# Layer norm reworked: variance from the mean of squares, with squares and their PSUM sums interleaved into the out-projection and combine loops

A Trainium2 kernel in raw Bass, reviewed for correctness before it was run.

## The reference

~~~python
import math
import jax, jax.numpy as jnp
from jax import lax
import numpy as np
D_MODEL = 1024
BATCH = 1
SEQ = 128
DEPTH = 2
DEC_BATCH = 1
DEC_SEQ = 256
PAST_LEN = 128
GRID_W = 64
N_HEADS = 4
DK = D_MODEL // 8
DV = D_MODEL // 4
DK_TOT = N_HEADS * DK
DV_TOT = N_HEADS * DV
GATE_RANK = 16
GATE_TAU = 16.0
CHUNK = 64
N_GLA = (DEPTH + 1) // 2
N_MLSTM = DEPTH // 2
GLA_IN = 2 * DK_TOT + 2 * DV_TOT + 2 * GATE_RANK
MLSTM_IN = 2 * DK_TOT + 2 * DV_TOT + 4 * N_HEADS
N_GROUPS = 4
EXPERTS_PER_GROUP = 8
N_EXPERTS = N_GROUPS * EXPERTS_PER_GROUP
D_EXPERT = D_MODEL // 4
TOP_K_IN_GROUP = 2
DN_ALPHA = (2.0 * DEPTH) ** 0.25
DN_BETA = (8.0 * DEPTH) ** -0.25
LN_EPS = 1e-5
kernel_name = "hybrid_gla_mlstm_hmoe_diffusion_step"
F32 = jnp.float32
def _layernorm(x, g, b):
    xf = x.astype(F32)
    mu = jnp.mean(xf, -1, keepdims=True)
    var = jnp.mean(jnp.square(xf - mu), -1, keepdims=True)
    return ((xf - mu) * lax.rsqrt(var + LN_EPS) * g + b).astype(x.dtype)
def _to_heads(a, d):
    B, T, _ = a.shape
    return a.reshape(B, T, N_HEADS, d).transpose(0, 2, 1, 3).astype(F32)
def _flip(a):
    return jnp.flip(a, axis=2)
def _head_norm(o, g):
    mu = jnp.mean(o, -1, keepdims=True)
    var = jnp.mean(jnp.square(o - mu), -1, keepdims=True)
    o = (o - mu) * lax.rsqrt(var + LN_EPS)
    B, H, T, _ = o.shape
    return o.transpose(0, 2, 1, 3).reshape(B, T, H * DV) * g
def _grid_posemb(T):
    rows = T // GRID_W
    r, cidx = jnp.meshgrid(jnp.arange(rows), jnp.arange(GRID_W), indexing="ij")
    nf = D_MODEL // 4
    freqs = jnp.exp(-math.log(10000.0) * jnp.arange(nf, dtype=F32) / nf)
    def emb(p):
        a = p.reshape(-1).astype(F32)[:, None] * freqs
        return jnp.concatenate([jnp.sin(a), jnp.cos(a)], -1)
    return jnp.concatenate([emb(r), emb(cidx)], -1)
def _gla_chunked(q, k, v, g, S0):
    B, H, T, _ = q.shape
    N = T // CHUNK
    q = q.reshape(B, H, N, CHUNK, DK)
    k = k.reshape(B, H, N, CHUNK, DK)
    v = v.reshape(B, H, N, CHUNK, DV)
    b = jnp.cumsum(g.reshape(B, H, N, CHUNK, DK), axis=3)
    b_last = b[:, :, :, -1]
    b_ref = b[:, :, :, CHUNK // 2:CHUNK // 2 + 1]
    mask = jnp.tril(jnp.ones((CHUNK, CHUNK), dtype=bool))
    a = jnp.einsum("bhncd,bhnsd->bhncs", q * jnp.exp(b - b_ref), k * jnp.exp(b_ref - b))
    a = jnp.where(mask, a, 0.0)
    o_intra = jnp.einsum("bhncs,bhnse->bhnce", a, v)
    d_state = jnp.einsum("bhncd,bhnce->bhnde", k * jnp.exp(b_last[:, :, :, None] - b), v)
    decay = jnp.exp(b_last)
    def step(S, inp):
        d, u = inp
        return d[..., None] * S + u, S
    S_f, S_starts = lax.scan(step, S0, (jnp.moveaxis(decay, 2, 0), jnp.moveaxis(d_state, 2, 0)))
    S_starts = jnp.moveaxis(S_starts, 0, 2)
    o_inter = jnp.einsum("bhncd,bhnde->bhnce", q * jnp.exp(b), S_starts)
    return (o_intra + o_inter).reshape(B, H, T, DV), S_f
def _mlstm_chunked(q, k, v, i_pre, log_f, C0, n0, m0):
    B, H, T, _ = q.shape
    N = T // CHUNK
    q = q.reshape(B, H, N, CHUNK, DK)
    k = k.reshape(B, H, N, CHUNK, DK)
    v = v.reshape(B, H, N, CHUNK, DV)
    i_pre = i_pre.reshape(B, H, N, CHUNK)
    b = jnp.cumsum(log_f.reshape(B, H, N, CHUNK), axis=-1)
    b_last = b[..., -1]
    mask = jnp.tril(jnp.ones((CHUNK, CHUNK), dtype=bool))
    d_log = jnp.where(mask, b[..., :, None] - b[..., None, :] + i_pre[..., None, :], -jnp.inf)
    a = b_last[..., None] - b + i_pre
    m_loc = jnp.max(a, -1)
    kw = k * jnp.exp(a - m_loc[..., None])[..., None]
    kv_loc = jnp.einsum("bhncd,bhnce->bhnde", kw, v)
    k_loc = jnp.sum(kw, axis=3)
    def step(carry, inp):
        C, n, m = carry
        bl, ml, kvl, kl = inp
        m_new = jnp.maximum(bl + m, ml)
        s_old = jnp.exp(bl + m - m_new)
        s_loc = jnp.exp(ml - m_new)
        C_new = s_old[..., None, None] * C + s_loc[..., None, None] * kvl
        n_new = s_old[..., None] * n + s_loc[..., None] * kl
        return (C_new, n_new, m_new), (C, n, m)
    mv = lambda t: jnp.moveaxis(t, 2, 0)
    (C_f, n_f, m_f), (C_s, n_s, m_s) = lax.scan(
        step, (C0, n0, m0), (mv(b_last), mv(m_loc), mv(kv_loc), mv(k_loc)))
    C_s = jnp.moveaxis(C_s, 0, 2)
    n_s = jnp.moveaxis(n_s, 0, 2)
    m_s = jnp.moveaxis(m_s, 0, 2)
    l_inter = b + m_s[..., None]
    m_i = jnp.maximum(l_inter, jnp.max(d_log, -1))
    s = jnp.einsum("bhncd,bhnsd->bhncs", q, k) * jnp.exp(d_log - m_i[..., None])
    e_inter = jnp.exp(l_inter - m_i)
    num = jnp.einsum("bhncs,bhnse->bhnce", s, v) + e_inter[..., None] * jnp.einsum("bhncd,bhnde->bhnce", q, C_s)
    den = jnp.sum(s, -1) + e_inter * jnp.einsum("bhncd,bhnd->bhnc", q, n_s)
    h = num / jnp.maximum(jnp.abs(den), jnp.exp(-m_i))[..., None]
    return h.reshape(B, H, T, DV), C_f, n_f, m_f
def _gla_mixer(h, w_in, w_gate, b_gate, norm_g, w_out, S0_f, S0_b):
    B, T, _ = h.shape
    p = h @ w_in
    q, k, v, r, glr = jnp.split(p, [DK_TOT, 2 * DK_TOT, 2 * DK_TOT + DV_TOT, 2 * DK_TOT + 2 * DV_TOT], axis=-1)
    glr = glr.reshape(B, T, 2, GATE_RANK)
    g = jax.nn.log_sigmoid((jnp.einsum("btzr,zrk->btzk", glr, w_gate) + b_gate).astype(F32)) / GATE_TAU
    g_f = _to_heads(g[:, :, 0], DK)
    g_b = _to_heads(g[:, :, 1], DK)
    qh = _to_heads(q, DK) * (DK ** -0.5)
    kh = _to_heads(k, DK)
    vh = _to_heads(v, DV)
    o_f, S_f = _gla_chunked(qh, kh, vh, g_f, S0_f.astype(F32))
    o_b, S_b = _gla_chunked(_flip(qh), _flip(kh), _flip(vh), _flip(g_b), S0_b.astype(F32))
    o = _head_norm(o_f + _flip(o_b), norm_g) * jax.nn.silu(r.astype(F32))
    return o.astype(h.dtype) @ w_out, S_f, S_b
def _mlstm_mixer(h, w_in, b_gates, norm_g, w_out, C0_f, n0_f, m0_f, C0_b, n0_b, m0_b):
    B, T, _ = h.shape
    p = h @ w_in
    q, k, v, og, gt = jnp.split(p, [DK_TOT, 2 * DK_TOT, 2 * DK_TOT + DV_TOT, 2 * DK_TOT + 2 * DV_TOT], axis=-1)
    gt = (gt.reshape(B, T, 4, N_HEADS).astype(F32) + b_gates).transpose(2, 0, 3, 1)
    i_f, f_f, i_b, f_b = gt[0], gt[1], gt[2], gt[3]
    qh = _to_heads(q, DK) * (DK ** -0.5)
    kh = _to_heads(k, DK)
    vh = _to_heads(v, DV)
    h_f, C_f, n_f, m_f = _mlstm_chunked(qh, kh, vh, i_f, jax.nn.log_sigmoid(f_f),
                                        C0_f.astype(F32), n0_f.astype(F32), m0_f.astype(F32))
    h_b, C_b, n_b, m_b = _mlstm_chunked(_flip(qh), _flip(kh), _flip(vh), _flip(i_b), _flip(jax.nn.log_sigmoid(f_b)),
                                        C0_b.astype(F32), n0_b.astype(F32), m0_b.astype(F32))
    o = _head_norm(h_f + _flip(h_b), norm_g) * jax.nn.sigmoid(og.astype(F32))
    return o.astype(h.dtype) @ w_out, (C_f, n_f, m_f), (C_b, n_b, m_b)
def _hier_moe(h, w_group, b_group, w_expert, b_expert, w_gate, w_up, w_down):
    B, T, D = h.shape
    hf = h.reshape(B * T, D)
    glog = (hf @ w_group + b_group).astype(F32)
    gprob = jax.nn.softmax(glog, -1)
    gsel = jnp.argmax(glog, -1)
    gw = jnp.take_along_axis(gprob, gsel[:, None], 1)[:, 0]
    elog = (hf @ w_expert + b_expert).astype(F32).reshape(-1, N_GROUPS, EXPERTS_PER_GROUP)
    elog_sel = jnp.take_along_axis(elog, gsel[:, None, None], 1)[:, 0]
    top_p, top_i = lax.top_k(jax.nn.softmax(elog_sel, -1), TOP_K_IN_GROUP)
    top_p = top_p / jnp.sum(top_p, -1, keepdims=True)
    eid = gsel[:, None] * EXPERTS_PER_GROUP + top_i
    comb = jnp.sum(jax.nn.one_hot(eid, N_EXPERTS, dtype=F32) * (gw[:, None] * top_p)[..., None], axis=1)
    a = jnp.einsum("nd,edf->nef", hf, w_gate)
    u = jnp.einsum("nd,edf->nef", hf, w_up)
    hid = jax.nn.silu(a) * u * comb[..., None].astype(h.dtype)
    return jnp.einsum("nef,efd->nd", hid, w_down).reshape(B, T, D)
def _modulation(cvec, w, b):
    return (jax.nn.silu(cvec) @ w + b).reshape(cvec.shape[0], 6, D_MODEL)
def setup_inputs(seed: int = 0) -> dict:
    key = jax.random.key(seed)
    ks = jax.random.split(key, 32)
    nrm = lambda k, shape, s: jax.random.normal(k, shape, F32) * s
    gla_w_in = nrm(ks[8], (N_GLA, D_MODEL, GLA_IN), D_MODEL ** -0.5)
    gla_w_in = gla_w_in.at[:, :, 2 * DK_TOT:2 * DK_TOT + DV_TOT].multiply(DN_BETA)
    mlstm_w_in = nrm(ks[13], (N_MLSTM, D_MODEL, MLSTM_IN), D_MODEL ** -0.5)
    mlstm_w_in = mlstm_w_in.at[:, :, 2 * DK_TOT:2 * DK_TOT + DV_TOT].multiply(DN_BETA)
    f_base = jnp.linspace(3.0, 6.0, N_HEADS, dtype=F32)
    gate_base = jnp.zeros((4, N_HEADS), F32).at[1].set(f_base).at[3].set(f_base)
    return {
        "x_prompt": nrm(ks[0], (BATCH, SEQ, D_MODEL), 1.0),
        "x_sample": nrm(ks[1], (DEC_BATCH, DEC_SEQ, D_MODEL), 1.0),
        "state_gla_S": nrm(ks[2], (DEC_BATCH, N_GLA, 2, N_HEADS, DK, DV), 0.5),
        "state_mlstm_C": nrm(ks[3], (DEC_BATCH, N_MLSTM, 2, N_HEADS, DK, DV), 0.5),
        "state_mlstm_n": nrm(ks[4], (DEC_BATCH, N_MLSTM, 2, N_HEADS, DK), 0.5),
        "state_mlstm_m": nrm(ks[5], (DEC_BATCH, N_MLSTM, 2, N_HEADS), 1.0),
        "c": nrm(ks[6], (DEC_BATCH, D_MODEL), 1.0),
        "c_ctx": nrm(ks[7], (D_MODEL,), 1.0),
        "gla_w_in": gla_w_in,
        "gla_w_gate": nrm(ks[9], (N_GLA, 2, GATE_RANK, DK_TOT), GATE_RANK ** -0.5),
        "gla_b_gate": nrm(ks[10], (N_GLA, 2, DK_TOT), 0.1),
        "gla_norm_g": 1.0 + nrm(ks[11], (N_GLA, DV_TOT), 0.02),
        "gla_w_out": nrm(ks[12], (N_GLA, DV_TOT, D_MODEL), DV_TOT ** -0.5 * DN_BETA),
        "mlstm_w_in": mlstm_w_in,
        "mlstm_b_gates": gate_base + nrm(ks[14], (N_MLSTM, 4, N_HEADS), 0.1),
        "mlstm_norm_g": 1.0 + nrm(ks[15], (N_MLSTM, DV_TOT), 0.02),
        "mlstm_w_out": nrm(ks[16], (N_MLSTM, DV_TOT, D_MODEL), DV_TOT ** -0.5 * DN_BETA),
        "adaln_w": nrm(ks[17], (DEPTH, D_MODEL, 6 * D_MODEL), 0.5 * D_MODEL ** -0.5),
        "adaln_b": nrm(ks[18], (DEPTH, 6 * D_MODEL), 0.02),
        "ln_g": 1.0 + nrm(ks[19], (DEPTH, 2, D_MODEL), 0.02),
        "ln_b": nrm(ks[20], (DEPTH, 2, D_MODEL), 0.02),
        "moe_w_group": nrm(ks[21], (DEPTH, D_MODEL, N_GROUPS), D_MODEL ** -0.5),
        "moe_b_group": nrm(ks[22], (DEPTH, N_GROUPS), 0.01),
        "moe_w_expert": nrm(ks[23], (DEPTH, D_MODEL, N_EXPERTS), D_MODEL ** -0.5),
        "moe_b_expert": nrm(ks[24], (DEPTH, N_EXPERTS), 0.01),
        "moe_w_gate": nrm(ks[25], (DEPTH, N_EXPERTS, D_MODEL, D_EXPERT), D_MODEL ** -0.5),
        "moe_w_up": nrm(ks[26], (DEPTH, N_EXPERTS, D_MODEL, D_EXPERT), D_MODEL ** -0.5),
        "moe_w_down": nrm(ks[27], (DEPTH, N_EXPERTS, D_EXPERT, D_MODEL), D_EXPERT ** -0.5 * DN_BETA),
    }
def reference(x_prompt, x_sample, state_gla_S, state_mlstm_C, state_mlstm_n, state_mlstm_m, c, c_ctx,
              gla_w_in, gla_w_gate, gla_b_gate, gla_norm_g, gla_w_out,
              mlstm_w_in, mlstm_b_gates, mlstm_norm_g, mlstm_w_out,
              adaln_w, adaln_b, ln_g, ln_b,
              moe_w_group, moe_b_group, moe_w_expert, moe_b_expert, moe_w_gate, moe_w_up, moe_w_down):
    Bc = x_prompt.shape[0]
    x_ctx = x_prompt
    x_lat = x_sample + _grid_posemb(x_sample.shape[1]).astype(x_sample.dtype)[None]
    gla_states, ml_C, ml_n, ml_m = [], [], [], []
    for l in range(DEPTH):
        s = l // 2
        mod_c = _modulation(c_ctx[None], adaln_w[l], adaln_b[l])[:, None]
        mod_l = _modulation(c, adaln_w[l], adaln_b[l])[:, None]
        h_c = x_ctx * (1.0 + mod_c[:, :, 1]) + mod_c[:, :, 0]
        h_l = x_lat * (1.0 + mod_l[:, :, 1]) + mod_l[:, :, 0]
        if l % 2 == 0:
            z = jnp.zeros((Bc, N_HEADS, DK, DV), F32)
            y_c, S_f, S_b = _gla_mixer(h_c, gla_w_in[s], gla_w_gate[s], gla_b_gate[s], gla_norm_g[s], gla_w_out[s], z, z)
            y_l, _, _ = _gla_mixer(h_l, gla_w_in[s], gla_w_gate[s], gla_b_gate[s], gla_norm_g[s], gla_w_out[s],
                                   state_gla_S[:, s, 0], state_gla_S[:, s, 1])
            gla_states.append(jnp.stack([S_f, S_b], 1))
        else:
            zC = jnp.zeros((Bc, N_HEADS, DK, DV), F32)
            zn = jnp.zeros((Bc, N_HEADS, DK), F32)
            zm = jnp.zeros((Bc, N_HEADS), F32)
            y_c, st_f, st_b = _mlstm_mixer(h_c, mlstm_w_in[s], mlstm_b_gates[s], mlstm_norm_g[s], mlstm_w_out[s],
                                           zC, zn, zm, zC, zn, zm)
            y_l, _, _ = _mlstm_mixer(h_l, mlstm_w_in[s], mlstm_b_gates[s], mlstm_norm_g[s], mlstm_w_out[s],
                                     state_mlstm_C[:, s, 0], state_mlstm_n[:, s, 0], state_mlstm_m[:, s, 0],
                                     state_mlstm_C[:, s, 1], state_mlstm_n[:, s, 1], state_mlstm_m[:, s, 1])
            ml_C.append(jnp.stack([st_f[0], st_b[0]], 1))
            ml_n.append(jnp.stack([st_f[1], st_b[1]], 1))
            ml_m.append(jnp.stack([st_f[2], st_b[2]], 1))
        x_ctx = _layernorm(DN_ALPHA * x_ctx + mod_c[:, :, 2] * y_c, ln_g[l, 0], ln_b[l, 0])
        x_lat = _layernorm(DN_ALPHA * x_lat + mod_l[:, :, 2] * y_l, ln_g[l, 0], ln_b[l, 0])
        h_c = x_ctx * (1.0 + mod_c[:, :, 4]) + mod_c[:, :, 3]
        h_l = x_lat * (1.0 + mod_l[:, :, 4]) + mod_l[:, :, 3]
        moe_args = (moe_w_group[l], moe_b_group[l], moe_w_expert[l], moe_b_expert[l],
                    moe_w_gate[l], moe_w_up[l], moe_w_down[l])
        x_ctx = _layernorm(DN_ALPHA * x_ctx + mod_c[:, :, 5] * _hier_moe(h_c, *moe_args), ln_g[l, 1], ln_b[l, 1])
        x_lat = _layernorm(DN_ALPHA * x_lat + mod_l[:, :, 5] * _hier_moe(h_l, *moe_args), ln_g[l, 1], ln_b[l, 1])
    dt = x_prompt.dtype
    new_gla_S = jnp.stack(gla_states, 1).astype(dt)
    new_mlstm_C = jnp.stack(ml_C, 1).astype(dt)
    new_mlstm_n = jnp.stack(ml_n, 1).astype(dt)
    new_mlstm_m = jnp.stack(ml_m, 1).astype(dt)
    return (x_ctx, x_lat, new_gla_S, new_mlstm_C, new_mlstm_n, new_mlstm_m)
_drawn_inputs = setup_inputs
def setup_inputs(seed=0):
    import zlib
    import numpy as np
    out = dict(_drawn_inputs(seed))
    spreads = {}
    factors = {'state_gla_S': 8.0,
     'state_mlstm_C': 5.97,
     'state_mlstm_n': 8.0,
     'state_mlstm_m': 8.0,
     'gla_norm_g': 30.366,
     'mlstm_norm_g': 51.872,
     'moe_b_group': 35.703,
     'moe_b_expert': 43.125}
    for name, (base, spread) in spreads.items():
        noise = np.random.default_rng([zlib.crc32(name.encode()), seed]).standard_normal(out[name].shape)
        drawn = base * np.exp(spread * noise) if base else spread * noise
        out[name] = __import__('jax').numpy.asarray(drawn.astype(out[name].dtype))
    for name, factor in factors.items():
        out[name] = (out[name] * factor).astype(out[name].dtype)
    return out
~~~

## The kernel before

This version passed the check below.

Parts that the change does not touch are left out, as marked.

~~~python
from contextlib import ExitStack
import numpy as np
import concourse.bass as bass
from concourse import mybir
F32 = mybir.dt.float32
BF16 = mybir.dt.bfloat16
I32 = mybir.dt.int32
ALU = mybir.AluOpType
ACT = mybir.ActivationFunctionType
AX = mybir.AxisListType.X
P = 128
D = 1024
KD = D // P
DEPTH = 2
N_CTX, N_LAT = 128, 256
N = N_CTX + N_LAT
NT = N // P
GRID_W = 64
H = 4
DK, DV = 128, 256
MV = DV // P
RANK = 16
TAU = 16.0
CH = 64
NCH = N // CH
NGRP, EPG = 4, 8
NE = NGRP * EPG
DE = 256
FE = DE // P
EPS = 1e-5
ALPHA = (2.0 * DEPTH) ** 0.25
CAP = 96
NS = 2 * N
NSP = NS + CAP
MAXJ = (NS - 1) // CAP
SC = NS // P
G = 2
PIECE = 2048
MODW = PIECE // KD
BIG = 3.0e38
STREAMS = ((0, 0, N_CTX), (1, N_CTX, N))
G_MOD, G_HEAD, G_OUT, G_EXP = (8, 0), H, 2, NE
LAYER_AT = (0, G_MOD[0] + G_HEAD + G_OUT + G_EXP)
N_GROUPS = (LAYER_AT[1], LAYER_AT[1] + G_HEAD + G_OUT + G_EXP)
HEAD_AT = (G_MOD[0], LAYER_AT[1])
M2 = 3
N_M2 = M2 * NE // 2
AFTER = ((0, 3), (1, 0), (1, 3))
OUT_W = (256, 128, 128)
OUT_CHUNKS = [(j, c) for j in range(3) for c in range(OUT_W[j] // P)]
OUT_BANK = {2: 6, 3: 7, 4: 2}
N_STATES = 10
CHAIN = {(1, 0): (2, 3, 4, 5), (1, 1): (5, 4, 3, 2), (0, 0): (0, 1), (0, 1): (1, 0)}
def chain_steps(dirs):
    out = []
    for s in range(4):
        for lat, d in CHAIN:
            if d in dirs and s < len(CHAIN[lat, d]):
                out.append((lat, d, s, CHAIN[lat, d][s], (not lat) or s < 3))
    return out
def state_places(l):
    past, out = {}, []
    for dirs in (((0, 1),) if l == 0 else ((0,), (1,))):
        for lat, d, s, n, more in chain_steps(dirs):
            if more:
                out.append((6 + n % 2, past.get(n % 2)))
                past[n % 2] = len(out) - 1
    return out
def is_neg(v):
    return isinstance(v, int) and v < 0
def backbone_step(nc, A, O):
    ctx = ExitStack()
    with ctx:
        def sb(name, shape, dt=F32):
            return ctx.enter_context(nc.sbuf_tensor(name, shape, dt))
        def sem(name):
            return ctx.enter_context(nc.semaphore(name))
        bank = [ctx.enter_context(nc.psum_tensor(f"bank{i}", [P, 512], F32)) for i in range(8)]
        ring = sb("ring", [P, G, 3, PIECE])
        xT = sb("xT", [P, KD, N])
        hT = sb("hT", [P, KD, N])
        modrow = hT[0:2, 0:4, :].rearrange("p a b -> p (a b)")[:, 0:G * 2 * MODW].rearrange("p (a b) -> p a b", a=G)
        m0acc = hT[:, 4:8, :].rearrange("p a b -> p (a b)")[:, 0:G * 2 * MODW].rearrange("p (a b c) -> p a b c", a=G, b=2)
        mod_banks = (bank[2], bank[5])
        zT = sb("zT", [P, KD, N])
        st0 = sb("st0", [P, 2 * H, DV])
        n0 = sb("n0", [P, 2 * H])
# ... lines 88 to 102 left out
        ident = sb("ident", [P, P])
        ones_d = sb("ones_d", [P, P])
        ones_v = sb("ones_v", [P, P])
        ones = sb("ones", [P, P])
# ... lines 107 to 113 left out
        ramp = sb("ramp", [P, EPG])
        epst = sb("epst", [P, 1])
        onet = sb("onet", [P, 1])
        jcap = sb("jcap", [1, MAXJ, NE])
        eidx = sb("eidx", [1, MAXJ, NE])
        REGION = 22656
        region = sb("region", [P, REGION])
        taken = {"mix": 0, "moe": 0}
        def part(stage, *dims):
# ... lines 123 to 128 left out
                v = v.rearrange("p (a b) -> p a b", a=dims[0])
            if len(dims) == 3:
                v = v.rearrange("p (a b c) -> p a b c", a=dims[0], b=dims[1])
            if len(dims) == 4:
                v = v.rearrange("p (a b c d) -> p a b c d", a=dims[0], b=dims[1], c=dims[2])
            return v
        oT = part("mix", KD, N)
        wgt = oT[:, :, 0:P]
        early = oT.rearrange("p a b -> p (a b)")
        slot_i = early[:, 0:NS].bitcast(I32)
        posc = early[:, NS:NS + KD // 2 * GRID_W].rearrange("p (a b) -> p a b", b=GRID_W)
        posr = early[:, NS + KD // 2 * GRID_W:NS + KD // 2 * (GRID_W + N_LAT // GRID_W)].rearrange("p (a b) -> p a b", a=KD // 2)
        qT = part("mix", 2, N)
        kT = part("mix", 2, N)
        vt = part("mix", 2, NT, DV)
        rT = part("mix", 2, MV, N)
        ktok = part("mix", 2, NT, P)
        am = sb("am", [P, 2, N])
        st = part("mix", 4, 2, DV)
        wgate = st.rearrange("p a b c -> p (a b c)")[0:2 * RANK, 0:2 * H * DK].rearrange("p (a b) -> p a b", a=2)
        sfin = part("mix", 2, 2, DV)
        num = part("mix", MV, N)
        nsq = part("mix", MV, N)
        rs = part("mix", N)
        base_e = taken["mix"]
        ea = part("mix", 2 * H, N)
        eb = part("mix", 2 * H, N)
        ed = part("mix", 2 * H, N)
        ec = zT
        dec = sb("dec", [P, 2 * H, NCH])
        taken["mix"] = base_e
        graw = part("mix", 4, N)
        rows = [part("mix", 2, N) for _ in range(7)]
        lf, bcum, urow, wrow, einr, mir, ulr = rows
        dtmp, rden = graw[:, 0, :], graw[:, 1, :]
        expd, emt = graw[:, 2:4, :], bcum
        einb = lf
        qe = part("mix", 2, N)
        nb = part("mix", 2, 2, P)
        nb0 = part("mix", P)
        mst = sb("mst", [H, 2, 2, 5])
        decr = sb("decr", [H, 2, NCH])
        cols = sb("cols", [P, 12, H])
        nfin = sb("nfin", [P, 2 * H])
        mfin = sb("mfin", [H, 2])
        xg = part("moe", KD, NSP)
        yg = part("moe", KD, NSP)
        htok = part("moe", NT, D)
        cw = part("moe", SC, N)
        ysl = region[:, 0:SC * D].rearrange("p (a b) -> p a b", a=SC)
        sel = region[:, KD * NSP:KD * NSP + NT * NS].rearrange("p (a b) -> p a b", a=NT)
        pw = zT[:, 0:6, :].rearrange("p a b -> p (a b)").rearrange("p (a b) -> p a b", a=NT)
        htw = hT[:, 0:2, :].rearrange("p a b -> p (a b)")
        m2w = zT[:, :, :].rearrange("p a b -> p (a b)").rearrange("p (m k n) -> p m k n", m=M2, k=KD)
        m2acc = hT[:, 0:2, :].rearrange("p a b -> p (a b)").rearrange("p (m s n) -> p m s n", m=M2, s=2)
        sg = part("moe", 2, FE, CAP)
        hid = part("moe", 2, FE, CAP)
        lgt = part("moe", NT, NGRP + NE)
        R = {n: sb("r_" + n, [P, NT]) for n in ("gmax", "gpm", "gsum", "gw", "m1", "m2", "pm", "dd", "den", "w1", "w2", "s1", "s2")}
# ... lines 188 to 199 left out
        offi = sb("offi", [1, NE], I32)
        xrow = [hT[0:1, 2 + i, 0:MAXJ * NE].rearrange("p (a b) -> p a b", a=MAXJ) for i in range(4)]
        xone = hT[0:1, 6, 0:MAXJ * NE]
        xlist = sb("xlist", [1, 2 * MAXJ + 1])
        xlisti = sb("xlisti", [1, 2 * MAXJ + 1], I32)
        S = {n: sem(n) for n in (
            "small_in", "c_in", "x_in", "state_in", "consts", "silu_c", "m0_acc", "m0_step", "m0_used", "mod_sb", "m2_acc", "m2_step", "m2_used", "z_norm", "y_ready", "mod_ready", "h_ready",
            "pj_ready", "pj_free", "gates_in", "logit_sb", "gate_sp", "gate_d", "e_ready",
            "scaled", "kt_ready", "kt_sb", "sc_ready", "am_ready", "num_ready", "num_sb", "ds_ready",
            "state_ready", "mean_ready", "cent", "sq_ready", "var_ready", "std_ready", "o_ready", "den_free", "num_cp",
            "fin_state", "yscaled", "z_ready", "lmean", "lcent", "lsq", "lvar", "lstd",
            "rt_ready", "rt_done", "gexp_in", "gexp", "assign", "ranks", "slots", "lists", "pw_ready", "xg_ready",
            "cw_ready", "gu_ready", "sg_ready", "hid_ready", "dn_ready", "ya_done", "yd_done", "ysl_ready",
# ... lines 213 to 218 left out
        X = [{n: sem(f"x{n}{l}") for n in ("land", "gu", "sg", "hid", "dn", "ya", "yd")} for l in range(DEPTH)]
        SMALL = [(modb[:, :, :], A["modb"]), (lng[:, :, :], A["lng"]), (lnb[:, :, :], A["lnb"]),
# ... lines 221 to 223 left out
        N_SMALL = 16 * len(SMALL)
        N_CONST = 18
        PJ_HEAD = 2 + NT + MV
        N_PJ_L0 = 1 + 2 * H + H * PJ_HEAD + KD + 2 * NT + 2 * KD + SC + 2 * SC + KD
        PJ_END = [[1 + 2 * H + PJ_HEAD * (h + 1) for h in range(H)],
# ... lines 229 to 296 left out
        def _(pool):
# ... lines 298 to 302 left out
            ready = lambda ins: ins.then_inc(S["consts"], 1)
            ready(pool.memset(ones_d[:, :], 1.0 / D))
            ready(pool.memset(ones_v[:, :], 1.0 / DV))
            ready(pool.memset(ones[:, :], 1.0))
            ready(pool.memset(onesb[:, :], 1.0))
            ready(pool.memset(epst[:, :], EPS))
            ready(pool.memset(onet[:, :], 1.0))
            own(pool.memset(wgate[:, :, :], 0.0))
# ... lines 311 to 352 left out
            for l in range(DEPTH):
# ... lines 354 to 358 left out
                if l == 0:
                    pool.wait_ge(S["cw_ready"], 1)
                    mod_chunks(0)
                    with pool.Fori(1, NE // G) as i:
                        mod_chunks(i)
                    pool.wait_ge(S["z_ready"], 2 * KD)
                    own(pool.memset(wgt, 0.0))
                    for y in range(4):
# ... lines 367 to 374 left out
        def _(pe):
            n_pj = [0]
            def pj():
                n = n_pj[0]
                n_pj[0] += 1
                if n >= 2:
                    pe.wait_ge(S["pj_free"], n - 1)
                return bank[n % 2]
            read_pieces = []
            def mm(out, lhsT, rhs, start, stop):
                ins = pe.matmul(out, lhsT, rhs, start=start, stop=stop, skip_group_check=True)
                if read_pieces and start and not stop:
                    ins.then_inc(used[read_pieces.pop()], 1)
                return ins
            n_ds = [0]
            def piece(l, g, j):
                gg = LAYER_AT[l] + g
                pe.wait_ge(landed[gg % G][j], 16 * (gg // G + 1))
                return ring[:, gg % G, j, :]
            def modulation():
                def rows(i, u):
# ... lines 396 to 432 left out
            def project_half(l, h, i):
                if h >= H:
                    return
                n = i // 2
                j = (0, 0, 1, 1, 1, 2, 2)[n]
# ... lines 438 to 442 left out
                for k in range(i % 2 * KD // 2, (i % 2 + 1) * KD // 2):
                    if j == 1:
                        t = n - 2
                        ins = mm(b[:, 0:DV], hT[:, k, t * P:(t + 1) * P], w[:, k, :], k == 0, k == KD - 1)
                    else:
                        c = n if n < 2 else n - 5
                        ins = mm(b[:, 0:N], w[:, k, c * P:(c + 1) * P], hT[:, k, :], k == 0, k == KD - 1)
                if i % 2 == 1:
                    ins.then_inc(S["pj_ready"], 1)
# ... lines 452 to 456 left out
            def head_mean(l, h):
                n = l * H + h
                pe.wait_ge(S["num_sb"], n + 1)
                for m in range(MV):
                    ins = mm(bank[4][:, 0:N], ones_v[:, :], num[:, m, :], m == 0, m == MV - 1)
                ins.then_inc(S["mean_ready"], 1)
            def head_var(l, h):
# ... lines 464 to 601 left out
            def out_products(l, c, heads):
# ... lines 603 to 608 left out
                    else:
                        out_banks[c] = pj()
                for k in range(MV * heads[0], MV * heads[-1] + MV):
                    ins = mm(out_banks[c][:, 0:N], w[:, k, at * P:(at + 1) * P], oT[:, k, :], k == 0, k == KD - 1)
                return ins
            def finish_heads(l):
                begun = 0
                pe.wait_ge(S["o_ready"], (l + 1) * H - 1)
                pe.wait_ge(S["state_ready"], N_STATES * H * (l + 1))
                for step in ((head_mean, 1, head_var, 2) if l == 0 else (2, head_mean, 1, head_var, 2)):
                    if isinstance(step, int):
                        for _ in range(step):
                            out_products(l, begun, list(range(H - 1)))
                            begun += 1
                    else:
                        step(l, H - 1)
                return begun
            def out_projection(l, begun):
                pe.wait_ge(S["o_ready"], (l + 1) * H)
                for c in range(KD):
                    j, at = OUT_CHUNKS[c % len(OUT_CHUNKS)]
                    out_products(l, c, [H - 1] if c < begun else list(range(H))).then_inc(S["pj_ready"], 1)
                    if c >= 1:
                        norm_mean(2 * l, c - 1)
                    if at == OUT_W[j] // P - 1:
                        read_pieces.append(j)
            def norm_mean(x, k):
                pe.wait_ge(S["z_ready"], x * KD + k + 1)
                return mm(bank[4][:, 0:N], ones_d[:, :], zT[:, k, :], k == 0, k == KD - 1)
            def layer_norm(x):
                norm_mean(x, KD - 1).then_inc(S["lmean"], 1)
                for k in range(KD):
                    pe.wait_ge(S["lsq"], x * KD + k + 1)
                    ins = mm(bank[5][:, 0:N], ones_d[:, :], hT[:, k, :], k == 0, k == KD - 1)
                ins.then_inc(S["lvar"], 1)
            def route(l):
                w = NGRP + NE
                for t in range(NT):
                    c = slice(t * w, (t + 1) * w)
                    mm(bank[4][:, c], ones[0:1, :], brt[0:1, l, :], True, False)
                    for k in range(KD):
                        pe.wait_ge(S["h_ready"], (2 * l + 1) * KD + k + 1)
                        ins = mm(bank[4][:, c], hT[:, k, t * P:(t + 1) * P], wrt[:, l, k, :], False, k == KD - 1)
                ins.then_inc(S["rt_ready"], 1)
                for t in range(NT):
                    for q in range(2):
                        b = pj()
                        for k in range(4):
                            ins = pe.transpose(b[:, k * P:(k + 1) * P], hT[:, 4 * q + k, t * P:(t + 1) * P], ident[:, :])
                        ins.then_inc(S["pj_ready"], 1)
                pe.wait_ge(S["assign"], l + 1)
                for t in range(NT):
                    for s in range(t + 1):
                        mm(bank[5][:, t * NE:(t + 1) * NE], (trib if s == t else onesb)[:, :], mb[:, s, :], s == 0, s == t)
                for s in range(NT):
                    ins = mm(bank[5][:, NT * NE:(NT + 1) * NE], onesb[:, :], mb[:, s, :], s == 0, s == NT - 1)
                ins.then_inc(S["ranks"], 1)
            def gather(l):
                for q in range(2):
# ... lines 668 to 679 left out
            def gate_up(l, u, off, out, sig, turn=None):
                for j in range(2):
# ... lines 682 to 688 left out
                    if j == 0 and sig is None:
                        ins.then_inc(used[0], 1)
                return ins
            def down(u, hb, b0, b1):
                w = ring[:, u, 2, :].rearrange("p (k n) -> p k n", k=FE)
                for k in range(KD):
                    o = (b0 if k < 4 else b1)[:, (k % 4) * CAP:(k % 4 + 1) * CAP]
                    for f in range(FE):
                        ins = mm(o, w[:, f, k * P:(k + 1) * P], hid[:, hb, f, :], f == 0, f == FE - 1)
                return ins
            def experts(l):
                g0 = HEAD_AT[l] + G_HEAD + G_OUT
                e0 = l * NE
                def slots_of(e):
                    return [pe.value_load(offi[0:1, bass.ds(e + u, 1)], min_val=0, max_val=NS) for u in range(G)]
                def up_step(e, u, turn, off):
                    if not (isinstance(e, int) and e0 + e < 2):
                        pe.wait_ge(S["hid_ready"], e + (e0 - 1))
                    ins = gate_up(l, u, off, bank[2 + u], None, turn * 16 + 16 * (g0 // G + 1))
                    ins.then_inc(S["gu_ready"], 1)
                    return ins
                def down_step(e, u, turn):
                    pe.wait_ge(landed[u][2], turn * 16 + 16 * (g0 // G + 1))
# ... lines 712 to 743 left out
                        pe.wait_ge(X[l]["hid"], i + 1)
                        down(0, 0, bank[4], bank[5]).then_inc(X[l]["dn"], 1)
                        pe.wait_ge(X[l]["ya"], i + 1)
                        pe.wait_ge(X[l]["yd"], i + 1)
            def combine(l):
                pe.wait_ge(S["ya_done"], (l + 1) * NE)
                pe.wait_ge(S["yd_done"], (l + 1) * NE)
                pe.wait_ge(S["cw_ready"], l + 1)
                if l == 0:
                    pe.wait_ge(S["mod_ready"], 2)
                for c in range(SC):
                    for q in range(2):
                        b = pj()
                        for k in range(4):
                            ins = pe.transpose(b[:, k * P:(k + 1) * P], yg[:, 4 * q + k, c * P:(c + 1) * P], ident[:, :])
                        ins.then_inc(S["pj_ready"], 1)
                pe.wait_ge(S["ysl_ready"], l + 1)
                for k in range(KD):
                    b = pj()
                    for c in range(SC):
                        ins = mm(b[:, 0:N], ysl[:, c, k * P:(k + 1) * P], cw[:, c, :], c == 0, c == SC - 1)
                    ins.then_inc(S["pj_ready"], 1)
                    if k >= 1:
                        norm_mean(2 * l + 1, k - 1)
            pe.wait_ge(S["silu_c"], 1)
            for l in range(DEPTH):
                if l == 0:
                    modulation()
                    pe.wait_ge(S["small_in"], N_SMALL)
                    b = pj()
                    for k in range(KD):
                        pe.wait_ge(S["h_ready"], k + 1)
                        ins = mm(b[0:2 * RANK, 0:N], wglr[:, k, :], hT[:, k, :], k == 0, k == KD - 1)
                    ins.then_inc(S["pj_ready"], 1)
                    pe.wait_ge(S["gates_in"], 1)
                    pe.wait_ge(S["wgate_in"], 32)
                    for d in range(2):
                        for h in range(H):
                            b = pj()
                            mm(b[:, 0:N], wgate[:, d, h * DK:(h + 1) * DK], num[0:2 * RANK, 0, :], True, True)\
                                .then_inc(S["pj_ready"], 1)
                else:
                    pe.wait_ge(S["wgt_in"], 64)
                    b = pj()
                    for k in range(KD):
                        pe.wait_ge(S["h_ready"], 2 * l * KD + k + 1)
                        ins = mm(b[:, 0:N], wgt[:, k, :], hT[:, k, :], k == 0, k == KD - 1)
                    ins.then_inc(S["pj_ready"], 1)
                for n in range(PJ_HEAD):
# ... lines 793 to 818 left out
        def _(act):
# ... lines 820 to 830 left out
            def pj():
                n_pj[0] += 1
                act.wait_ge(S["pj_ready"], n_pj[0])
                return bank[(n_pj[0] - 1) % 2]
            def free(ins):
                ins.then_inc(S["pj_free"], 1)
            def project(l, h, n):
                if h >= H:
                    return
                b = h % 2
                if h >= 2 and n == 0:
# ... lines 842 to 852 left out
            def head_square(l, h):
                act.wait_ge(S["cent"], l * H + h + 1)
                f(nsq[:, :, :], num[:, :, :], ACT.Square).then_inc(S["sq_ready"], 1)
            def head_std(l, h):
                act.wait_ge(S["var_ready"], l * H + h + 1)
                if l * H + h >= 1:
                    act.wait_ge(S["o_ready"], l * H + h)
                f(rs, bank[4][:, 0:N], ACT.Sqrt, bias=epst[:, 0:1]).then_inc(S["std_ready"], 1)
            def attend_gla(h):
                for d in range(2):
# ... lines 863 to 876 left out
                for m in range(MV):
                    ins = f(num[:, m, :], bank[2 + m][:, 0:N], ACT.Copy)
                ins.then_inc(S["num_sb"], 1)
            def take_sums(h, d):
# ... lines 881 to 883 left out
                for m in range(MV):
                    ins = f((num, nsq)[d][:, m, :], bank[2 + m][:, 0:N], ACT.Copy)
                ins.then_inc(S["num_cp"], 1)
            def attend_mlstm(h):
# ... lines 888 to 896 left out
                for d in range(2):
                    e = 2 * h + d
                    if e >= 2:
                        act.wait_ge(S["am_ready"], 2 * H + e - 1)
                    o = pj()
                    for t in range(NT):
                        ins = f(expd[:, d, t * P:(t + 1) * P], o[:, t * P:(t + 1) * P], ACT.Exp, scale=-1.0,
                                bias=cols[:, d * NT + t, h:h + 1])
                    free(ins)
                    if e >= 2:
                        act.wait_ge(S["am_ready"], 2 * H + e - 1)
                    free(f(einb[:, d, :], pj()[:, 0:N], ACT.Copy))
                    if e >= 2:
                        act.wait_ge(S["den_free"], e - 1)
                    free(f(emt[:, d, :], pj()[:, 0:N], ACT.Copy))
                project(1, h + 1, 0)
                if h >= 1:
                    head_square(1, h - 1)
                    head_std(1, h - 1)
                for n in range(1, PJ_HEAD):
                    if n == 3:
                        take_sums(h, 0)
                    project(1, h + 1, n)
                take_sums(h, 1)
            def normalise(x):
                for k in range(KD):
                    act.wait_ge(S["lcent"], x * KD + k + 1)
                    f(hT[:, k, :], zT[:, k, :], ACT.Square).then_inc(S["lsq"], 1)
                act.wait_ge(S["lvar"], x + 1)
                f(rs, bank[5][:, 0:N], ACT.Sqrt, bias=epst[:, 0:1]).then_inc(S["lstd"], 1)
                for k in range(KD):
                    act.wait_ge(S["z_norm"], x * KD + k + 1)
                    if x < len(AFTER):
                        for c, a, z in STREAMS:
                            ins = f(hT[:, k, a:z], zT[:, k, a:z], ACT.Identity, scale=cg[:, k, c:c + 1], bias=cb[:, k, c:c + 1])
                        ins.then_inc(S["h_ready"], 1)
                    else:
                        f(xT[:, k, :], zT[:, k, :], ACT.Identity, scale=lng[:, x, k:k + 1], bias=lnb[:, x, k:k + 1])\
                            .then_inc(S["y_ready"], 1)
            def scaled_by_gate(l, x, p):
                act.wait_ge(S["mod_ready"], 2 if x == 1 else l + 1)
                for k in range(KD):
                    b = pj()
                    if x % 2 == 0 and k in OUT_BANK:
                        b = bank[OUT_BANK[k]]
                    for s, a, z in STREAMS:
                        ins = f(zT[:, k, a:z], b[:, a:z], ACT.Copy, scale=mod[:, l, p * KD + k, s:s + 1])
                    ins.then_inc(S["pj_free"], 1)
                    act.wait_ge(S["pj_free"], n_pj[0])
                    act.sem_inc(S["yscaled"], 1)
            for l in range(DEPTH):
                if l == 0:
                    with act.Fori(0, G_MOD[0] // G) as i:
                        for u in range(G):
                            act.wait_ge(used[0], i * G + (u + 1))
                            f(modrow[:, u, :], mod_banks[u][0:2, :], ACT.Copy).then_inc(S["mod_sb"], 1)
                if l == 0:
                    act.wait_ge(S["small_in"], N_SMALL)
                    act.wait_ge(S["consts"], N_CONST)
                    free(f(num[0:2 * RANK, 0, :], pj()[0:2 * RANK, 0:N], ACT.Copy))
                    act.wait_ge(S["pj_free"], n_pj[0])
                    act.sem_inc(S["gates_in"], 1)
                    for i in range(2 * H):
                        free(f(ea[:, i, :], pj()[:, 0:N], ACT.Identity, bias=bgate[:, i:i + 1]))
                    act.wait_ge(S["pj_free"], n_pj[0])
                    act.sem_inc(S["logit_sb"], 1)
                    own(f(eb, ea, ACT.Abs))
                    own(f(eb, eb, ACT.Exp, scale=-1.0))
                    f(eb, eb, ACT.Ln, bias=onet[:, 0:1]).then_inc(S["gate_sp"], 1)
                    for n in range(PJ_HEAD - MV):
                        project(l, 0, n)
                    act.wait_ge(S["gate_d"], 1)
                    f(ec[:, :, :], ea, ACT.Exp, scale=-1.0 / TAU).then_inc(S["e_ready"], 1)
                    f(eb, eb, ACT.Exp, scale=-1.0 / TAU).then_inc(S["e_ready"], 1)
                    f(ed, ed, ACT.Exp, scale=1.0 / TAU).then_inc(S["e_ready"], 1)
# ... lines 972 to 975 left out
                else:
# ... lines 977 to 983 left out
                    own(f(mir[0:H], mir[0:H], ACT.Exp, scale=-1.0))
                    f(mir[0:H], mir[0:H], ACT.Ln, bias=onet[0:H, 0:1]).then_inc(S["exp_out"], 1)
                    for n in range(PJ_HEAD):
                        project(l, 0, n)
# ... lines 988 to 1061 left out
        def _(dve):
# ... lines 1063 to 1067 left out
            def behind(ins):
                steps[0] += 1
                return ins.then_inc(S["dve_step"], 1)
            def catch_up():
                dve.wait_ge(S["dve_step"], steps[0])
# ... lines 1073 to 1087 left out
                        if k == 0:
                            ins = dve.tensor_scalar(acc, w, c, None, ALU.mult)
                        else:
                            ins = dve.scalar_tensor_tensor(out=acc, in0=w, scalar=c, in1=acc, op0=ALU.mult, op1=ALU.add)
                    ins.then_inc(S["m2_step" if k < KD - 1 else "m2_acc"], 1)
            def modulate(l, p):
                for k in range(KD):
                    for s, a, z in STREAMS:
                        ins = dve.tensor_scalar(hT[:, k, a:z], xT[:, k, a:z], mod[:, l, (p + 1) * KD + k, s:s + 1],
                                                mod[:, l, p * KD + k, s:s + 1], ALU.mult, ALU.add)
                    ins.then_inc(S["h_ready"], 1)
            def residual(x):
                if x < len(AFTER):
                    l, p = AFTER[x]
                    scale, shift = (mod[:, l, i * KD:(i + 1) * KD, :] for i in (p + 1, p))
                    behind(dve.tensor_tensor(cg[:, :, :], scale, lng[:, x, :].unsqueeze(2).broadcast_to([P, KD, 2]), ALU.mult))
                    own(dve.tensor_tensor(cb[:, :, :], scale, lnb[:, x, :].unsqueeze(2).broadcast_to([P, KD, 2]), ALU.mult))
                    own(dve.tensor_tensor(cb[:, :, :], cb[:, :, :], shift, ALU.add))
                for k in range(KD):
                    dve.wait_ge(S["yscaled"], x * KD + k + 1)
                    dve.scalar_tensor_tensor(out=zT[:, k, :], in0=xT[:, k, :], scalar=ALPHA, in1=zT[:, k, :],
                                             op0=ALU.mult, op1=ALU.add).then_inc(S["z_ready"], 1)
            def normalise(x):
                dve.wait_ge(S["lmean"], x + 1)
                for k in range(KD):
                    dve.tensor_tensor(zT[:, k, :], zT[:, k, :], bank[4][:, 0:N], ALU.subtract).then_inc(S["lcent"], 1)
                dve.wait_ge(S["lstd"], x + 1)
                own(dve.reciprocal(rs, rs))
                for k in range(KD):
                    dve.tensor_tensor(zT[:, k, :], zT[:, k, :], rs, ALU.mult).then_inc(S["z_norm"], 1)
                if x < len(AFTER):
                    dve.wait_ge(S["z_norm"], (x + 1) * KD)
                    for k in range(KD):
                        behind(dve.tensor_scalar(xT[:, k, :], zT[:, k, :], lng[:, x, k:k + 1], lnb[:, x, k:k + 1], ALU.mult, ALU.add))
                    catch_up()
            def states(l, h, dirs, n_ds, between):
                step = 0
                for lat, d, s, n, more in chain_steps(dirs):
                    if not more:
                        continue
                    if s != step:
                        between(step)
                        step = s
                    i = n_ds[0]
                    n_ds[0] += 1
                    dve.wait_ge(S["ds_ready"], i + 1)
                    last = not lat and s == 1
                    new = sfin[:, h % 2, d, :] if last else st[:, 2 * lat + d, (s + 1) % 2, :]
                    old = (st0[:, d * H + h, :] if lat else None) if s == 0 else st[:, 2 * lat + d, s % 2, :]
                    bk, _ = state_places(l)[i - N_STATES * (l * H + h)]
                    up = bank[bk][:, 0:DV]
                    dc = dec[:, d * H + h, n:n + 1] if l == 0 else \
                        dec[:, :, :].rearrange("p a b -> p (a b)")[:, (h * 2 + d) * NCH + n:(h * 2 + d) * NCH + n + 1]
                    if last and l * H + h >= 2:
# ... lines 1142 to 1159 left out
            def head_norm(l, h):
# ... lines 1161 to 1164 left out
                for m in range(MV):
                    ins = dve.tensor_tensor(num[:, m, :], num[:, m, :], bank[4][:, 0:N], ALU.subtract)
                ins.then_inc(S["cent"], 1)
            def head_scale(l, h):
                b = h % 2
                dve.wait_ge(S["cent"], l * H + h + 1)
                dve.wait_ge(S["std_ready"], l * H + h + 1)
                own(dve.reciprocal(rs, rs))
                for m in range(MV):
                    behind(dve.scalar_tensor_tensor(out=num[:, m, :], in0=num[:, m, :], scalar=hng[:, l, 2 * h + m:2 * h + m + 1],
                                                    in1=rs, op0=ALU.mult, op1=ALU.mult))
                catch_up()
                for m in range(MV):
                    ins = dve.tensor_tensor(oT[:, 2 * h + m, :], num[:, m, :], rT[:, b, m, :], ALU.mult)
                ins.then_inc(S["o_ready"], 1)
            def mod_piece(i, u):
# ... lines 1181 to 1210 left out
            for l in range(DEPTH):
# ... lines 1212 to 1215 left out
                if l == 0:
                    dve.wait_ge(S["gate_sp"], 1)
                    own(dve.scalar_tensor_tensor(out=ea, in0=ea, scalar=0.0, in1=eb, op0=ALU.min, op1=ALU.subtract))
                    for d in range(2):
                        for h in range(H):
# ... lines 1221 to 1224 left out
                    for d in range(2):
                        v = [e[:, d * H:(d + 1) * H, :].rearrange("p a (n c) -> p (a n) c", c=CH) for e in (ea, eb, ed)]
                        ref, last = (CH // 2, CH - 1) if d == 0 else (CH - 1 - CH // 2, 0)
                        for dst, at in ((v[0], ref), (v[1], last)):
                            ins = behind(dve.tensor_tensor(dst, v[2], v[2][:, :, at:at + 1].broadcast_to([P, H * NCH, CH]), ALU.subtract))
                    catch_up()
                    dve.sem_inc(S["gate_d"], 1)
                else:
# ... lines 1233 to 1236 left out
                    g2 = graw[0:H].rearrange("p (d y) n -> p d y n", y=2)
                    own(dve.scalar_tensor_tensor(out=lf[0:H], in0=g2[:, :, 1, :], scalar=0.0, in1=mir[0:H], op0=ALU.min, op1=ALU.subtract))
                    for d in range(2):
                        r = slice(None) if d == 0 else slice(None, None, -1)
                        behind(dve.tensor_tensor_scan(bcum[0:H, d, r], keep[0:H, :], lf[0:H, d, r], 0.0, ALU.mult, ALU.add))
                    catch_up()
                    own(dve.tensor_tensor(urow[0:H], g2[:, :, 0, :], bcum[0:H], ALU.subtract))
                    for d in range(2):
                        r = slice(None) if d == 0 else slice(None, None, -1)
# ... lines 1246 to 1249 left out
                    for lat, d, s, n, more in chain_steps((0, 1)):
# ... lines 1251 to 1254 left out
                        behind(dve.tensor_tensor(mst[:, lat, d, s + 1:s + 2], wrow[0:H, d, last:last + 1], bcum[0:H, d, last:last + 1], ALU.add))
                        behind(dve.tensor_scalar(einr[0:H, d, c], wrow[0:H, d, c], m, -1.0, ALU.subtract, ALU.mult))
                        behind(dve.tensor_scalar(ulr[0:H, d, c], urow[0:H, d, c], wrow[0:H, d, last:last + 1], None, ALU.subtract))
                        behind(dve.tensor_scalar(decr[:, d, n:n + 1], wrow[0:H, d, last:last + 1], m, -1.0, ALU.subtract, ALU.mult))
                        catch_up()
                    behind(dve.tensor_copy(mfin[:, :], mst[:, 0, :, 2]))
# ... lines 1261 to 1282 left out
                for h in range(H):
# ... lines 1284 to 1302 left out
                    else:
# ... lines 1304 to 1317 left out
                        for d in range(2):
# ... lines 1319 to 1331 left out
                            dve.wait_ge(S["num_cp"], e + 1)
                            dst = (num, nsq)[d]
                            own(dve.tensor_tensor(dst[:, :, :], dst[:, :, :], rden.unsqueeze(1).broadcast_to([P, MV, N]), ALU.mult))
                            if d == 1:
                                own(dve.tensor_tensor(num[:, :, :], num[:, :, :], nsq[:, :, :], ALU.add))
                                dve.sem_inc(S["num_sb"], 1)
                        dve.sem_inc(S["fin_state"], 1)
# ... lines 1339 to 1356 left out
                first(goh[:, :, :], gl, R["gmax"][:, :], R["gpm"][:, :], NGRP)
                own(dve.tensor_tensor(gsc[:, :, :], gl, R["gmax"][:, :].unsqueeze(2).broadcast_to([P, NT, NGRP]), ALU.subtract))
                dve.sem_inc(S["gexp_in"], 1)
                for t in range(NT):
# ... lines 1361 to 1478 left out
def kernel(x_prompt, x_sample, state_gla_S, state_mlstm_C, state_mlstm_n, state_mlstm_m, c, c_ctx,
# ... lines 1480 to 1544 left out
    A = {n: nc.dram_tensor("in_" + n, a.shape, mybir.dt.from_np(a.dtype), kind="ExternalInput").ap() for n, a in ins.items()}
    O = {n: nc.dram_tensor("out_" + n, s, F32, kind="ExternalOutput").ap() for n, s in outs.items()}
# ... lines 1547 to 1552 left out
~~~

## The change

The change takes the centring pass off the layer-norm critical path. ScalarE squares each residual chunk as soon as `z_ready` reports it, and TensorE accumulates the squares in bank 5 alongside the means in bank 4 while the output projection or the combine is still running. VectorE then forms the variance as E[z²] − mean², ScalarE takes the square root, and VectorE applies `z*rs - mu*rs`. The mean is kept in `num[:, 0, :]`, which is idle at that point.

~~~diff
--- before.py
+++ after.py
@@ -149,8 +149,9 @@
         sfin = part("mix", 2, 2, DV)
         num = part("mix", MV, N)
         nsq = part("mix", MV, N)
         rs = part("mix", N)
+        mu = num[:, 0, :]
         base_e = taken["mix"]
         ea = part("mix", 2 * H, N)
         eb = part("mix", 2 * H, N)
         ed = part("mix", 2 * H, N)
@@ -629,19 +630,22 @@
                     j, at = OUT_CHUNKS[c % len(OUT_CHUNKS)]
                     out_products(l, c, [H - 1] if c < begun else list(range(H))).then_inc(S["pj_ready"], 1)
                     if c >= 1:
                         norm_mean(2 * l, c - 1)
+                    if c >= 2:
+                        norm_square(2 * l, c - 2)
                     if at == OUT_W[j] // P - 1:
                         read_pieces.append(j)
             def norm_mean(x, k):
                 pe.wait_ge(S["z_ready"], x * KD + k + 1)
                 return mm(bank[4][:, 0:N], ones_d[:, :], zT[:, k, :], k == 0, k == KD - 1)
+            def norm_square(x, k):
+                pe.wait_ge(S["lsq"], x * KD + k + 1)
+                return mm(bank[5][:, 0:N], ones_d[:, :], hT[:, k, :], k == 0, k == KD - 1)
             def layer_norm(x):
                 norm_mean(x, KD - 1).then_inc(S["lmean"], 1)
-                for k in range(KD):
-                    pe.wait_ge(S["lsq"], x * KD + k + 1)
-                    ins = mm(bank[5][:, 0:N], ones_d[:, :], hT[:, k, :], k == 0, k == KD - 1)
-                ins.then_inc(S["lvar"], 1)
+                norm_square(x, KD - 2)
+                norm_square(x, KD - 1).then_inc(S["lvar"], 1)
             def route(l):
                 w = NGRP + NE
                 for t in range(NT):
                     c = slice(t * w, (t + 1) * w)
@@ -764,8 +768,10 @@
                         ins = mm(b[:, 0:N], ysl[:, c, k * P:(k + 1) * P], cw[:, c, :], c == 0, c == SC - 1)
                     ins.then_inc(S["pj_ready"], 1)
                     if k >= 1:
                         norm_mean(2 * l + 1, k - 1)
+                    if k >= 2:
+                        norm_square(2 * l + 1, k - 2)
             pe.wait_ge(S["silu_c"], 1)
             for l in range(DEPTH):
                 if l == 0:
                     modulation()
@@ -917,14 +923,14 @@
                     if n == 3:
                         take_sums(h, 0)
                     project(1, h + 1, n)
                 take_sums(h, 1)
+            def square(x, k):
+                act.wait_ge(S["z_ready"], x * KD + k + 1)
+                f(hT[:, k, :], zT[:, k, :], ACT.Square).then_inc(S["lsq"], 1)
             def normalise(x):
-                for k in range(KD):
-                    act.wait_ge(S["lcent"], x * KD + k + 1)
-                    f(hT[:, k, :], zT[:, k, :], ACT.Square).then_inc(S["lsq"], 1)
-                act.wait_ge(S["lvar"], x + 1)
-                f(rs, bank[5][:, 0:N], ACT.Sqrt, bias=epst[:, 0:1]).then_inc(S["lstd"], 1)
+                act.wait_ge(S["lcent"], x + 1)
+                f(rs, rs, ACT.Sqrt, bias=epst[:, 0:1]).then_inc(S["lstd"], 1)
                 for k in range(KD):
                     act.wait_ge(S["z_norm"], x * KD + k + 1)
                     if x < len(AFTER):
                         for c, a, z in STREAMS:
@@ -943,8 +949,11 @@
                         ins = f(zT[:, k, a:z], b[:, a:z], ACT.Copy, scale=mod[:, l, p * KD + k, s:s + 1])
                     ins.then_inc(S["pj_free"], 1)
                     act.wait_ge(S["pj_free"], n_pj[0])
                     act.sem_inc(S["yscaled"], 1)
+                    if k >= 1:
+                        square(x, k - 1)
+                square(x, KD - 1)
             for l in range(DEPTH):
                 if l == 0:
                     with act.Fori(0, G_MOD[0] // G) as i:
                         for u in range(G):
@@ -1108,14 +1117,19 @@
                     dve.scalar_tensor_tensor(out=zT[:, k, :], in0=xT[:, k, :], scalar=ALPHA, in1=zT[:, k, :],
                                              op0=ALU.mult, op1=ALU.add).then_inc(S["z_ready"], 1)
             def normalise(x):
                 dve.wait_ge(S["lmean"], x + 1)
-                for k in range(KD):
-                    dve.tensor_tensor(zT[:, k, :], zT[:, k, :], bank[4][:, 0:N], ALU.subtract).then_inc(S["lcent"], 1)
+                own(dve.tensor_copy(mu, bank[4][:, 0:N]))
+                own(dve.tensor_tensor(rs, mu, mu, ALU.mult))
+                dve.wait_ge(S["lvar"], x + 1)
+                dve.scalar_tensor_tensor(out=rs, in0=rs, scalar=-1.0, in1=bank[5][:, 0:N], op0=ALU.mult, op1=ALU.add)\
+                   .then_inc(S["lcent"], 1)
                 dve.wait_ge(S["lstd"], x + 1)
                 own(dve.reciprocal(rs, rs))
+                own(dve.tensor_tensor(mu, mu, rs, ALU.mult))
                 for k in range(KD):
-                    dve.tensor_tensor(zT[:, k, :], zT[:, k, :], rs, ALU.mult).then_inc(S["z_norm"], 1)
+                    own(dve.tensor_tensor(zT[:, k, :], zT[:, k, :], rs, ALU.mult))
+                    dve.tensor_tensor(zT[:, k, :], zT[:, k, :], mu, ALU.subtract).then_inc(S["z_norm"], 1)
                 if x < len(AFTER):
                     dve.wait_ge(S["z_norm"], (x + 1) * KD)
                     for k in range(KD):
                         behind(dve.tensor_scalar(xT[:, k, :], zT[:, k, :], lng[:, x, k:k + 1], lnb[:, x, k:k + 1], ALU.mult, ALU.add))
~~~

## The check

The check is the build for the chip, then a run in the instruction-level simulator with its race detector on. The run must end, and the outputs must be finite and agree with the reference within bounds. The ways it can end:

A. it passes
B. a data race: two accesses to the same memory (SBUF, PSUM or DRAM) that nothing orders, a PSUM bank conflict among them
C. a semaphore race: a wait that different increments can meet, or an increment or clear that is not ordered with a wait and can change what the wait sees
D. deadlock or hang: instructions wait on each other for ever, whether the build finds the cycle, the simulator stops, or the run times out
E. NaN or inf turns up in an output or on the way
F. wrong values: finite, but they differ from the reference by more than the check allows
G. a read of memory that was never written or still holds another tile's data, or an access out of bounds
H. the build refuses the kernel: no space, an operand or instruction that the hardware rules do not allow, or a check of the builder such as low-precision accumulation
I. the chip stops the program with an error

## The review, before the run

**PSUM bank 4, next use (least trusted).**
- Writers are `norm_mean`, then `route`. The reader is now `own(dve.tensor_copy(mu, bank[4][:, 0:N]))`, which starts once `lmean` reaches x+1.
- In the old code, PE left `layer_norm` only after `lsq` reached (x+1)*KD. Each `lsq` followed an `lcent`, which came from a DVE read of bank 4. That chain ordered PE behind all eight reads.
- In the new code `lsq` comes from `square`, which waits only on `z_ready`. So `norm_square(x, KD - 1)` says nothing about the DVE copy.
- For x = 0 and 2, `route(l)` appears to come next. Its first instruction is `mm(bank[4][:, c], ones[0:1, :], brt[0:1, l, :], True, False)`, issued before any `pe.wait_ge(S["h_ready"], ...)`. It writes columns 0–35 on all 128 partitions, and the copy reads columns 0–383.
- PE's last waits are `z_ready` (x+1)*KD and `lsq` (x+1)*KD. Both can be met before the copy has started, so no semaphore path runs from the copy to this write.
- In time, two fp32 matmuls of 384 columns stand between `lmean` and the write, and the copy may usually win. That is not an order. The Trainium skill's PSUM page says a PE write and a VectorE read of one bank and quadrant must be guarded by semaphores.
- The call sequence between `layer_norm` and `route` is not shown. A wait there on something after the copy would close this.
- For x = 1 the next PE work goes to a `pj()` bank behind `h_ready`, so it is safe. After x = 3 there is none.

**Bank 5.**
- `norm_square` starts at c = 2 or k = 2. Neither `OUT_BANK` (6, 7, 2), the `pj` banks (0, 1) nor `norm_mean` (4) touches it, so the accumulation group is not cleared midway.
- Earlier head users finish before `o_ready`, `state_ready` and `num_sb`. The experts' `down` reads are closed by `ya_done` and `yd_done`.
- DVE reads it after `lvar`. For even x its next writer, the ranks matmul, waits for `assign`, which is later; for x = 1 PE's next work waits for `h_ready`, as for bank 4. Safe.

**Counts.**
- Squares 0–5 run inside the loop and 6 and 7 in `layer_norm`, eight per x. `lsq` gets eight per x; `lmean`, `lvar`, `lcent` and `lstd` get one each. The waits match.

**Deadlock.**
- At PE step c, `norm_square(c-2)` needs ACT's square c−2. ACT issues it after copying chunk c−1, whose `pj_ready` PE has already given. No cycle.

**`read_pieces`.**
- `norm_square(x, 0)` is now a start matmul at c = 2, so it can pop a piece.
- Layer 0: it pops 0, then c = 3 pops 1, c = 4 pops 2, c = 6 pops 0, c = 7 pops 1. The last 2 goes to `route`'s first start.
- Layer 1 (five begun): pieces 2 and 1 remain and are popped by `route` at t = 0 and 1.
- Each `used[j]` still gets two increments per layer, each after its reads. Safe.

**`mu` and `rs` storage.**
- `num` lies at 11520–12287 of the region and `rs` at 13056–13439, both inside `yg` (6912–13823).
- For odd x, PE's transposes of `yg` precede `lmean`. For even x, the last head's readers of `num` precede `o_ready`. The next writers follow `z_norm`. Safe.

**`hT` written earlier by the squares.**
- Projection and routing reads by PE precede the `pj_ready` that ACT waits for. The layer-1 modulation scratch is closed by `mod_ready` 2. Safe.

**`zT`.**
- DVE overwrites it only after `lstd`, which follows every square and every mean matmul. Safe.

**DVE chains.**
- `mu`, `rs` and the in-place `zT` multiplies use `own`; the `zT` subtracts hand over through `z_norm`. The variance step hands over through `lcent` and `lstd`. It takes one PSUM input, which is legal.

**Numerics.**
- fp32, with the mean well below the spread over 1024 features, so the subtraction loses little. `EPS` is still added under the root.

Chances: A 0.17, B 0.73, C 0.02, D 0.02, E 0.01, F 0.03, G 0.01, H 0.01, I 0.00.

Forecast: B

## The result

The version failed with a data race.

~~~text
PsumBankConflict: PSUM bank conflict (core 0): DVE READ(bank4) and the earlier PE WRITE(bank4) both use PSUM bank 4, partitions 0-31, and nothing orders them: the earlier instruction is PE instruction #681 and engine DVE is only synchronized with PE instructions through #678. Two engines may not access one 2048-byte PSUM bank within the same 32-partition quadrant at the same time, reads included and whether or not their bytes overlap (here partitions 0-127 on PE and 0-127 on DVE): the bank is one single-ported RAM per partition and the hardware does not arbitrate. On trn2 the NEFF runs to completion and NRT reports TRAINIUM_NC_ERROR_TYPE_PSUM_COLLISION (NRT_EXEC_COMPLETED_WITH_ERR, code 1004), a colliding read can return corrupted data and a colliding Activation or DVE write is mostly dropped; measured for every pairing of a PE write, an Activation read or write and a DVE read or write in one block, clean across quadrants and across banks. Order the two with a semaphore wait, or put them on different banks. (neuron-cc's scheduler fences such pairs, in a pass concourse does not run; Tile serializes the accesses to each PSUM bank.)
Prior Instruction I-1637 :  PE Matmult out=[dt.float32@bank4_set:[[512, 128], [1, 36]]] in=[dt.float32@brt_set:[[72, 1], [1, 36]], dt.float32@ones_set:[[128, 1], [1, 128]]] start_tensor_calc=True stop_tensor_calc=False tile_size=(32, 128) tile_position=(0, 0)  update:S[used2]++1
Current Instruction I-6229 : DVE TensorCopy wait:S[lmean]>=1 out=[dt.float32@region_set+11520:[[22656, 128], [1, 384]]] in=[dt.float32@bank4_set:[[512, 128], [1, 384]]]  update:S[dve_step]++1
~~~

## The repair

A later version passed the same check. Against the failing version:

~~~diff
--- before.py
+++ after.py
@@ -641,18 +641,19 @@
             def norm_square(x, k):
                 pe.wait_ge(S["lsq"], x * KD + k + 1)
                 return mm(bank[5][:, 0:N], ones_d[:, :], hT[:, k, :], k == 0, k == KD - 1)
             def layer_norm(x):
                 norm_mean(x, KD - 1).then_inc(S["lmean"], 1)
                 norm_square(x, KD - 2)
                 norm_square(x, KD - 1).then_inc(S["lvar"], 1)
             def route(l):
                 w = NGRP + NE
+                pe.wait_ge(S["lcent"], 2 * l + 1)
                 for t in range(NT):
                     c = slice(t * w, (t + 1) * w)
                     mm(bank[4][:, c], ones[0:1, :], brt[0:1, l, :], True, False)
                     for k in range(KD):
                         pe.wait_ge(S["h_ready"], (2 * l + 1) * KD + k + 1)
                         ins = mm(bank[4][:, c], hT[:, k, t * P:(t + 1) * P], wrt[:, l, k, :], False, k == KD - 1)
                 ins.then_inc(S["rt_ready"], 1)
                 for t in range(NT):
                     for q in range(2):
~~~

## Why

**The fault.** The change removed the path by which PE learned, before its first write in `route`, that DVE had finished with bank 4, and `route` had depended on that path.

In the passing version DVE read bank 4 in eight subtracts, each ending in `.then_inc(S["lcent"], 1)`. ACT squared chunk k only after `act.wait_ge(S["lcent"], x * KD + k + 1)`. PE's variance loop waited for `lsq` up to `(x+1)*KD`. When PE left `layer_norm`, all eight reads of bank 4 were therefore behind it, without any wait written for that purpose.

In the failing version three things differ:

- The squares moved to `square`, which waits only on `act.wait_ge(S["z_ready"], x * KD + k + 1)`.
- Bank 4 is now read once, by `own(dve.tensor_copy(mu, bank[4][:, 0:N]))`, after `dve.wait_ge(S["lmean"], x + 1)`.
- ACT now waits on `lcent` for the square root, no longer for the squares.

`lsq` can now reach `(x+1)*KD` whether or not the copy has begun. PE then enters `route` and issues `mm(bank[4][:, c], ones[0:1, :], brt[0:1, l, :], True, False)`, which stands before the `h_ready` wait.

**The message.** The prior instruction has `brt_set` as an input and writes 36 columns, which is `NGRP + NE`. The current one is the copy into `region_set+11520`, which is `num[:, 0, :]`, and it waits for `lmean>=1`, so x = 0 and l = 0.

The numbers fit. From `layer_norm` on, PE issues `norm_mean(x, KD - 1)`, two `norm_square` matmuls and then this write. With the write as #681, the `lmean` matmul is #678 if matmuls are numbered consecutively. That is exactly how far DVE is synchronized. The `update:S[used2]++1` is ring piece 2, left in `read_pieces` at c = 7 and popped by this start matmul. It has no part in the conflict.

**The repair.** The one added line is `pe.wait_ge(S["lcent"], 2 * l + 1)` at the head of `route`. `lcent` now rises once per norm, so after the norm x = 2l it stands at 2l + 1. It is raised by the variance instruction, which DVE issues after the copy and which depends on `mu` through `rs`. Its completion therefore follows the read of bank 4.

This is a real order between reader and writer, so it cures the race. It cannot close a cycle, because the `lmean` and `lvar` that `lcent` needs are both signalled before `route`. Its cost should be small, since the next matmul of `route` waits on `h_ready`, itself later than `lcent`.

The interleaved `norm_square` calls, bank 5, the variance arithmetic and the storage of `mu` stayed as they were, and the later version passed. They are not at fault.

**Not settled.** The run stopped at l = 0. The same gap exists at l = 1 by reading the code, but no message shows it. The tool calls the PE write the earlier of the two; it does not say by how much, or whether values came out wrong.

## On a chip

Yes, it can do harm. The Trainium skill's PSUM page says a TensorE write and a VectorE read of one bank and quadrant at the same time raise a collision error and can return wrong data; and if the write lands before the copy, the code shows that columns 0–35 of the mean are replaced by the `brt` values that this matmul writes. How often the two would meet on silicon was not run.

## The review in hindsight

The forecast was right, and the review named both instructions. The deciding step was to ask what `lsq` still proves after the change: "So `norm_square(x, KD - 1)` says nothing about the DVE copy." It then looked for PE's next write to bank 4 and found the first matmul of `route` ahead of any `h_ready` wait. The tool reported that pair.

Its count of `read_pieces` also held: "The last 2 goes to `route`'s first start" agrees with the `used2` update on the reported matmul.

One remark had thin support: "the copy may usually win". The tool lists the PE write as the earlier access, so the run gives that guess no backing. The review rightly did not let it stand in for an order.

## What to carry to other kernels

When a change starts a stage earlier by replacing its wait, list everything the old wait proved through the chain behind it, not only the data it was named for. Here `lsq` also told PE that bank 4 had been read. For each PSUM bank whose reader moved, find the next access by each other engine in its program order, including a bias matmul that stands ahead of the data wait, and name the semaphore that puts it after the new last read.
